# A change to a kernel

A Trainium2 kernel in raw Bass. Each change is traced through the code before it is run; then its result is given, and at the end why.

## The inputs

From the reference program:

~~~python
D_MODEL = 1024
BATCH = 1
SEQ = 256
DEPTH = 4
CTX_LEN = 256
GRID_W = 64
N_MIXERS = 3
EPS = 1e-6
NA_HEADS = 16
NA_HEAD_DIM = D_MODEL // NA_HEADS
NA_KH = 8
NA_KW = 16
NA_SCALE = NA_HEAD_DIM ** -0.5
RET_HEADS = 4
RET_QK_DIM = D_MODEL // RET_HEADS
RET_V_DIM = 2 * D_MODEL // RET_HEADS
RET_CHUNK = 128
ROPE_BASE = 10000.0
CONV_WIDTH = 31
FFN_HIDDEN = 2816
FFN_CONV_WIDTH = 3
N_NA_LAYERS = (DEPTH + 2) // 3
N_RET_LAYERS = (DEPTH + 1) // 3
N_CONV_LAYERS = DEPTH // 3
kernel_name = 'hybrid_na_retnet_conformer_dit'
F32 = jnp.float32
_drawn_inputs = setup_inputs
def setup_inputs(seed: int = 0) -> dict:
    key = jax.random.key(seed)
    ks = iter(jax.random.split(key, 48))
    D = D_MODEL
    def nrm(shape, scale):
        return jax.random.normal(next(ks), shape, F32) * scale
    base_logit = jnp.log(jnp.power(2.0, 5.0 + jnp.arange(RET_HEADS, dtype=F32)) - 1.0)
    return {
        'x': nrm((BATCH, SEQ, D), 1.0),
        'c': nrm((BATCH, D), 1.0),
        'ctx': nrm((BATCH, CTX_LEN, D), 1.0),
        'c_ctx': nrm((D,), 1.0),
        'ada_w': nrm((DEPTH, D, 6 * D), D ** -0.5),
        'ada_b': nrm((DEPTH, 6 * D), 0.02),
        'norm_mix': 1.0 + nrm((DEPTH, D), 0.1),
        'norm_ffn': 1.0 + nrm((DEPTH, D), 0.1),
        'na_w_qkv': nrm((N_NA_LAYERS, D, 3 * D), D ** -0.5),
        'na_w_o': nrm((N_NA_LAYERS, D, D), D ** -0.5),
        'na_q_gain': 1.0 + nrm((N_NA_LAYERS, NA_HEAD_DIM), 0.1),
        'na_k_gain': 1.0 + nrm((N_NA_LAYERS, NA_HEAD_DIM), 0.1),
        'na_rpb': nrm((N_NA_LAYERS, NA_HEADS, 2 * NA_KH - 1, 2 * NA_KW - 1), 0.1),
        'ret_w_q': nrm((N_RET_LAYERS, D, RET_HEADS * RET_QK_DIM), D ** -0.5),
        'ret_w_k': nrm((N_RET_LAYERS, D, RET_HEADS * RET_QK_DIM), D ** -0.5),
        'ret_w_v': nrm((N_RET_LAYERS, D, RET_HEADS * RET_V_DIM), D ** -0.5),
        'ret_w_g': nrm((N_RET_LAYERS, D, RET_HEADS * RET_V_DIM), D ** -0.5),
        'ret_w_o': nrm((N_RET_LAYERS, RET_HEADS * RET_V_DIM, D), (RET_HEADS * RET_V_DIM) ** -0.5),
        'ret_gn_gain': 1.0 + nrm((N_RET_LAYERS, RET_HEADS * RET_V_DIM), 0.1),
        'ret_decay_logit': base_logit + nrm((N_RET_LAYERS, 2, RET_HEADS), 0.1),
        'cv_w_pw1': nrm((N_CONV_LAYERS, D, 2 * D), D ** -0.5),
        'cv_b_pw1': nrm((N_CONV_LAYERS, 2 * D), 0.02),
        'cv_w_dw': nrm((N_CONV_LAYERS, CONV_WIDTH, D), CONV_WIDTH ** -0.5),
        'cv_b_dw': nrm((N_CONV_LAYERS, D), 0.02),
        'cv_ln_g': 1.0 + nrm((N_CONV_LAYERS, D), 0.1),
        'cv_ln_b': nrm((N_CONV_LAYERS, D), 0.02),
        'cv_w_pw2': nrm((N_CONV_LAYERS, D, D), D ** -0.5),
        'cv_b_pw2': nrm((N_CONV_LAYERS, D), 0.02),
        'ffn_w_up': nrm((DEPTH, D, 2 * FFN_HIDDEN), D ** -0.5),
        'ffn_w_dw': nrm((DEPTH, FFN_CONV_WIDTH, FFN_HIDDEN), FFN_CONV_WIDTH ** -0.5),
        'ffn_b_dw': nrm((DEPTH, FFN_HIDDEN), 0.02),
        'ffn_w_down': nrm((DEPTH, FFN_HIDDEN, D), FFN_HIDDEN ** -0.5),
    }
def setup_inputs(seed=0):
    import zlib
    import numpy as np
    out = dict(_drawn_inputs(seed))
    spreads = {}
    factors = {'na_q_gain': 4.091,
     'na_k_gain': 4.361,
     'na_rpb': 8.0,
     'cv_b_pw1': 8.0,
     'cv_b_dw': 8.0,
     'cv_ln_b': 8.0,
     'cv_b_pw2': 6.909,
     'ffn_b_dw': 3.375}
    for name, (base, spread) in spreads.items():
        noise = np.random.default_rng([zlib.crc32(name.encode()), seed]).standard_normal(out[name].shape)
        drawn = base * np.exp(spread * noise) if base else spread * noise
        out[name] = __import__('jax').numpy.asarray(drawn.astype(out[name].dtype))
    for name, factor in factors.items():
        out[name] = (out[name] * factor).astype(out[name].dtype)
    return out
~~~

## The kernel

This version passes the check below. Parts that the changes do not touch are left out, as marked.

~~~python
from contextlib import ExitStack
import numpy as np
import concourse.bass as bass
from concourse import mybir
F32 = mybir.dt.float32
F32R = mybir.dt.float32r
ALU = mybir.AluOpType
ACT = mybir.ActivationFunctionType
AX = mybir.AxisListType.X
P = 128
D = 1024
C = D // P
CTX = 256
SEQ = 256
T = CTX + SEQ
TB = T // P
# ... lines 17 to 20 left out
CT = slice(0, CTX)
XT = slice(CTX, T)
# ... lines 23 to 41 left out
FC = FFN_H // P
DOWN = (8, 8, 6)
SLOTS = 4
# ... lines 45 to 49 left out
FIRST_BANKS = (5, 6, 6, 4)
ADA_QK = 4
ADA_FIRST = ADA_START + ADA_QK
# ... lines 53 to 63 stand in the diff
FAR = 1e30
class Step:
    def __init__(self, first, per=0, i=0):
        self.first, self.per, self.i = first, per, i
        self.slot = first % SLOTS
        self.n = first + per * i
        self.lap = first // SLOTS + (per // SLOTS) * i
    def ahead(self, k):
        return Step(self.first + k, self.per, self.i)
def plan():
    group, tile, ready, cond = 0, 0, 0, 0
    layers = []
    for layer in range(DEPTH):
        p = {"mix": group, "mix_tile": tile, "mix_ready": ready}
        ready += 2 * C
        if layer % 3 == 0:
# ... lines 80 to 83 left out
            group, tile = p["o"] + 8, tile + 32
        elif layer % 3 == 1:
# ... lines 86 to 88 left out
            group, tile = p["o"] + 16, tile + 56
        else:
# ... lines 91 to 93 left out
            group, tile = p["o"] + 8, tile + 24
# ... lines 95 to 106 left out
        group, tile = p["down"] + C * len(DOWN), tile + 2 * FC + C
# ... lines 108 to 110 left out
class Heads:
    def __init__(self, layer):
        self.last = layer == DEPTH - 1
        self.blocks = (2, 3) if self.last else (0, 1, 2, 3)
        self.units = [(i, par, b) for i in range(C) for b in self.blocks for par in range(2)]
        self.n = len(self.units)
# ... lines 117 to 129 stand in the diff
        return sum(b < 2 for _, _, b in self.units[:n + 1])
def bodies(engine, count, unroll=False):
    if unroll:
        yield from range(count)
    else:
        with engine.Fori(0, count) as i:
            yield i
# ... lines 137 to 141 left out
def build(nc, x, ada, weights, ada_in, ada_bias, gain, na_gain, rpb, na_mask, rope, decay, dist, gn_gain,
# ... lines 143 to 145 left out
    with ctx:
        def sb(name, shape, dt=F32):
            return ctx.enter_context(nc.sbuf_tensor(name, shape, dt))
        def sem(name):
            return ctx.enter_context(nc.semaphore(name))
        X = sb("X", [P, C, T])
        Hhi = sb("Hhi", [P, C, T], F32R)
        Hlo = sb("Hlo", [P, C, T], F32R)
        Whi = sb("Whi", [P, SLOTS, GROUP], F32R)
        with nc.sbuf_tensor("raw", [P, SLOTS, GROUP], F32) as raw:
            pass
        Wlo = sb("Wlo", [P, SLOTS, GROUP], F32R)
        with nc.sbuf_tensor("scores_lo", [P, 6, T], F32R) as scores_lo:
            pass
        hb = sb("hb", [P, 2, T])
# ... lines 161 to 192 left out
        def region(*tensors):
            with ExitStack() as stack:
                return [stack.enter_context(nc.sbuf_tensor(n, s, dt)) for n, s, dt in tensors]
# ... lines 196 to 198 left out
        ada_raw, = region(("ada_raw", [P, 16, GROUP], F32))
        Ghi, Glo = region(("Ghi", [P, FC, T], F32R), ("Glo", [P, FC, T], F32R))
        _, first_squares = region(("first_skip", [P, 16 * GROUP], F32), ("first_squares", [P, C, T], F32))
        rows = hb[:, 0, :]
        cfull = hb[:, 1, 0:2 * C].rearrange("p (c s) -> p c s", s=2)
        _, ada_ring = region(("ada_skip", [P, MIXER], F32), ("ada_ring", [P, 4, GROUP], F32))
# ... lines 205 to 210 stand in the diff
        rel = rel_flat[:, CTX:].rearrange("p (h a k) -> p h a k", h=NA_HEADS, a=6)
        _, narrow_pT = region(
            ("narrow_skip", [P, 2 * C * T + TB * D + CTX + NA_HEADS * 6 * GRID_W + 2 * TB * CTX], F32),
            ("narrow_pT", [P, 2, 2, CTX], F32))
        _, rel_in = region(("na_qk", [P, 2 * C * T], F32), ("rel_in", [P, NA_HEADS // 2 * 6, GRID_W], F32))
        _, na_sq, na_root = region(("na_skip", [P, 2 * C * T + TB * D + CTX + NA_HEADS * 6 * GRID_W], F32),
# ... lines 217 to 230 left out
        U, Uhi, Ulo, odd, Wc, glu_s, Dhi, Dlo, w_hi, w_lo, one_d, pooled, products = region(
            ("U", [P, 2, 2, CTX + 2 * CONV_PAD], F32), ("Uhi", [P, 2, 2, CTX + 2 * CONV_PAD], F32R),
            ("Ulo", [P, 2, 2, CTX + 2 * CONV_PAD], F32R), ("odd", [P, 2, T], F32), ("Wc", [P, C, T], F32),
            ("glu_s", [P, 2, T], F32), ("Dhi", [P, 2, PE_TAPS, P], F32R), ("Dlo", [P, 2, PE_TAPS, P], F32R),
            ("w_hi", [P, C, PE_TAPS], F32R), ("w_lo", [P, C, PE_TAPS], F32R), ("one_d", [P, P], F32),
            ("pooled", [P, 2, T], F32), ("products", [P, PRODUCTS, T], F32))
        bank = [ctx.enter_context(nc.psum_tensor(f"bank{b}", [P, 512], F32)) for b in range(8)]
        first_ada = [sem(f"first_ada{s}") for s in range(16)]
# ... lines 239 to 244 stand in the diff
        cond_weighed = sem("cond_weighed")
        cond_scaled = sem("cond_scaled")
        cond_summed = sem("cond_summed")
# ... lines 248 to 253 left out
        lo_split = sem("lo_split")
        weights_used = sem("weights_used")
        tile_free = sem("tile_free")
# ... lines 257 to 280 left out
        h_ready = sem("h_ready")
# ... lines 282 to 350 left out
        FREE0 = 4
# ... lines 352 to 396 left out
        def _(sp):
# ... lines 398 to 418 left out
            for layer, p in enumerate(layers):
# ... lines 420 to 423 left out
                done = SLOTS * (ADA_QK - 1) if layer == 0 else 0
# ... lines 425 to 432 left out
        def _(pool):
# ... lines 434 to 456 left out
            def pairs_staged(layer):
# ... lines 458 to 462 left out
                for half in range(2):
                    if half:
                        pool.wait_ge(rel_ready, 2 * j + 1)
                    for par in range(2):
                        for a in range(6):
                            at = (j * NA_HEADS + some * half) * RPB_H * RPB_W + (a + 5 - par) * RPB_W - 48
                            src = bass.AP(rpb.tensor, at, [[1, GRID_W], [RPB_H * RPB_W, some], [1, GRID_W]])
                            dst = rel_in[:, :, :].rearrange("p (h a) k -> p h a k", a=6)
# ... lines 471 to 502 left out
                    out_tile = p["mix_tile"] + 24
# ... lines 504 to 520 left out
                    out_tile = p["mix_tile"] + 48
# ... lines 522 to 542 left out
                    out_tile = p["mix_tile"] + 16
# ... lines 544 to 551 left out
        def _(pe):
            t = nc.tensor
            def idle_products(count, b=7):
                for n in range(count):
                    t.transpose(bank[b][:, 0:P], ident[:, :], ident[:, :])
# ... lines 557 to 560 left out
            def three_moving(dst, st, w, hi, lo, start, stop):
                t.matmul(dst, hi, Whi[:, st.slot, w], start=start, stop=False)
                t.matmul(dst, lo, Whi[:, st.slot, w], start=False, stop=False)
                return t.matmul(dst, hi, Wlo[:, st.slot, w], start=False, stop=stop)
            def tile(index, static, groups, hi, lo, tok, ready=None):
                pe.wait_ge(tile_free, index + 1)
                dst, k, count = bank[static % 4], 0, sum(n for _, n in groups)
                for st, n in groups:
                    pe.wait_ge(lo_split, st.n + 1)
                    for q in range(n):
                        if ready:
                            pe.wait_ge(ready[0], ready[1] + k + 1)
                        last = three(dst[:, tok], st, slice(P * q, P * q + P), hi[:, k, tok], lo[:, k, tok],
                                     k == 0, k == count - 1)
                        k += 1
                    last.then_inc(weights_used, 1)
# ... lines 577 to 614 left out
            def last_halves(index, tiles, groups, hi, lo, r):
                for m in tiles:
                    pe.wait_ge(tile_free, index + m + 1)
                    k, count = 0, sum(n for _, n in groups[m])
                    for st, n in groups[m]:
                        pe.wait_ge(lo_split, st.n + 1)
                        for q in range(n):
                            last = three(bank[m][:, CT], st, slice(P * q, P * q + P), hi[:, k, CT], lo[:, k, CT],
                                         k == 0, k == count - 1)
                            k += 1
                    last.then_inc(ctx_made, 1)
                done = 0
                for m in tiles:
                    k = 0
                    for st, n in groups[m]:
                        for q in range(n):
                            if done == 5:
                                norm_sum(r, CT)
                            if done == 10:
                                norm_spread(r, CT)
                            last = three(bank[9 - m][:, XT], st, slice(P * q, P * q + P), hi[:, k, XT],
                                         lo[:, k, XT], k == 0, k == count - 1)
                            k, done = k + 1, done + 1
                        last.then_inc(weights_used, 1)
# ... lines 639 to 652 left out
            def norm_sum(r, tok):
                pe.wait_ge(sum_step, sum_first(r + 1) - (2 if tok == CT and HALVED[r] == 2 else 0))
# ... lines 655 to 663 left out
            def first_norm_sum():
                for n, (done, c) in enumerate(((first_added, 3), (first_added_too, 7))):
                    pe.wait_ge(done, 3)
# ... lines 667 to 680 left out
            def first_tile(step, m, chunks):
                pe.wait_ge(lo_split, step.n + 1)
                for k in chunks:
                    pe.wait_ge(h_ready, 2 * k + 2)
                    last = three(bank[m][:, :], step, slice(P * k, P * k + P), Hhi[:, k, :], Hlo[:, k, :],
                                 k == 0, k == C - 1)
                    if k == C - 1:
                        last.then_inc(weights_used, 1)
            def first_tiles(p, steps):
                pe.wait_ge(tile_free, p["mix_tile"] + 4)
# ... lines 691 to 709 left out
            def tokens_major(first, count, tile0):
                for i, peeled_off in peeled(pe, count // 2):
                    for y in range(2):
                        for b in range(TB):
                            if not peeled_off:
                                pe.wait_ge(tile_free, tile0 + b + 1 + TB * (y - 1) + 2 * TB * i)
                            elif V_BANKS[y][b] < 4:
                                pe.wait_ge(tile_free, tile0 + V_BANKS[y][b] + 1)
                        for quarter in range(4):
                            st = Step(first + 4 * y + quarter, 8, i)
                            pe.wait_ge(lo_split, st.n + 1)
                            for q in range(2):
                                k = 2 * quarter + q
                                for b in range(TB):
                                    tk = slice(P * b, P * b + P)
# ... lines 725 to 730 stand in the diff
                qk0 = 2 * C * j
                def head_sum(k_static, k, tok):
                    pe.wait_ge(qk_squared, qk0 + k + 1)
                    t.matmul(bank[4 + k_static % 2][:, tok], one_head[:, :], na_sq[:, k_static % 2, tok],
                             start=True, stop=True).then_inc(qk_summed, 1)
                for nth, tok in ((0, ALL), (1, XT if last_layer else ALL)):
                    for i, first in ((0, True), (1, False)) if layer == 0 else peeled(pe, 2):
# ... lines 738 to 749 left out
                            three_tiles(p["mix_tile"], steps[:3], p["mix_ready"], 2 * layer)
# ... lines 751 to 753 left out
                                tile(p["mix_tile"] + k, m, [(steps[m], C)], Hhi, Hlo, tok)
# ... lines 755 to 757 left out
                                ada_slice(n)
                            if layer == 0 and n < ADA_QK and m == 3:
                                ada_cols(ADA_START + n)
# ... lines 761 to 768 stand in the diff
                    half = slice(64 * par, 64 * par + 64)
                    if n >= 4:
                        pe.wait_ge(exped, h.u0 + n - 3)
# ... lines 772 to 778 left out
                def turn(n):
                    i, par, b = h.units[n]
# ... lines 781 to 789 left out
                    last.then_inc(p_turned, 1)
                def attend(n):
# ... lines 792 to 829 stand in the diff
                        three_tiles(p["mix_tile"], [Step(p["mix"] + m) for m in range(3)], p["mix_ready"], 2)
                    for m in range(3 if first else 0, 4):
                        tile(p["mix_tile"] + m + 4 * i, m, [(Step(p["mix"] + m, 4, i), C)], Hhi, Hlo, ALL)
                tokens_major(p["v"], 4, p["mix_tile"] + 16)
                pe.wait_ge(rope_step, 17)
                def scores(h):
                    for kb in range(TB):
                        if h and kb < 3:
                            pe.wait_ge(weighted, 3 * (h - 1) + kb + 1)
                        elif h == 0 and kb in (0, 2):
                            pe.wait_ge(tile_free, FREE0 + p["mix_tile"] + (28 if kb == 0 else 29))
                        dst = bank[kb][:, :] if kb < 2 else bank[2][:, CTX * (kb - 2):CTX * (kb - 1)]
# ... lines 842 to 846 left out
                def mix_values(h):
                    for kb in range(TB):
                        pe.wait_ge(score_lo, 3 * h + min(kb, 2) + 1)
                        for b in range(0 if kb < 2 else 2, TB):
                            if h and kb == 0:
                                pe.wait_ge(gn_done, TB * (h - 1) + b + 1)
                            if h == 0 and kb == 0 and b == 0:
                                pe.wait_ge(tile_free, FREE0 + p["mix_tile"] + 32)
# ... lines 855 to 870 left out
                            tile(p["mix_tile"] + 32 + m, m, [(Step(p["g"] + m), C)], Hhi, Hlo, ALL)
                    mix_values(h)
                tile(p["mix_tile"] + 34, 2, [(Step(p["g"] + 2), C)], Hhi, Hlo, ALL)
# ... lines 874 to 882 left out
                        tile(p["mix_tile"] + 32 + m + 4 * i, m, [(Step(p["g"] + m, 4, i), C)], Hhi, Hlo, ALL)
                groups = [[(Step(p["o"] + 2 * m), 8), (Step(p["o"] + 2 * m + 1), 8)] for m in range(C)]
                for m in range(C - 1):
                    tile(p["mix_tile"] + 48 + m, m, groups[m], Yhi, Ylo, ALL,
                         (tile_free, FREE0 + p["mix_tile"] + 32) if m == 0 else None)
                last_halves(p["mix_tile"] + 52, (3,), groups[4:], Yhi, Ylo, 3)
            def conv(p):
# ... lines 890 to 892 left out
                        three_tiles(p["mix_tile"], steps + [steps[1].ahead(1)], p["mix_ready"], 4)
                    else:
                        for m in range(1 if c == 1 else 0, 2):
                            tile(p["mix_tile"] + 2 * c + m, 2 * c + m, [(steps[m], C)], Hhi, Hlo, ALL)
                def taps_of(c):
# ... lines 898 to 902 left out
                    for n, tap in enumerate(pe_taps):
                        window = slice(tap, tap + CTX)
                        hi, lo = Uhi[:, k, :, window], Ulo[:, k, :, window]
                        dst = bank[6 + k][:, :].rearrange("p (s n) -> p s n", s=2)
# ... lines 907 to 947 left out
                groups = [[(Step(p["o"] + m), C)] for m in range(C)]
                for i, first in ((0, True), (1, False)):
                    if first:
                        two_tiles(p["mix_tile"] + 16, [Step(p["o"] + m) for m in range(2)], ALL, p["o_ready"])
                    for m in range(2 if first else 0, 4 if first else 2):
                        tile(p["mix_tile"] + 16 + m + 4 * i, m, groups[m if first else 4 + m], Hhi, Hlo, ALL)
                last_halves(p["mix_tile"] + 20, (2, 3), groups[4:], Hhi, Hlo, 5)
            def ffn(layer, p):
# ... lines 956 to 972 left out
                groups = [[(Step(p["down"] + 3 * m + q), DOWN[q]) for q in range(3)] for m in range(C)]
# ... lines 974 to 1004 left out
        def _(act):
            a = nc.scalar
            def split_group(st):
                act.wait_ge(raw_loaded[st.slot], 16 * (st.lap + 1))
                a.activation(Whi[:, st.slot, :], raw[:, st.slot, :], ACT.Copy).then_inc(hi_split, 1)
            def split(st):
                st = st.ahead(LEAD)
                if not isinstance(st.n, int) or st.n < n_groups:
                    split_group(st)
            def load_weights(n, per=0, i=0):
                act.dma_start(cond_w[:, n % COND_SLOTS, :], ada[4 * ADA_FIRST + n + per * i, :, :])\
                    .then_inc(cond_loaded[n % COND_SLOTS], 16)
            def sum_products(n, per=0, i=0):
                nth = shared_before(n)
                act.wait_ge(cond_scaled, nth + 1 + per * i)
                w = cond_w[:, n % COND_SLOTS, :]
                a.activation(w, w, ACT.Copy, accum_out=cond_sum[:, n % COND_SLOTS, 0:1]).then_inc(cond_summed, 1)
            def reload(n, end, per=0, i=0):
                if n + COND_SLOTS < end:
                    if shared(n):
                        act.wait_ge(cond_summed, shared_before(n) + 1 + per * i)
                    else:
                        act.wait_ge(cond_weighed, weighed(n) + per * i)
                    load_weights(n + COND_SLOTS, per, i)
            def square_last(r, tok):
                if tok == CT:
                    act.wait_ge(ctx_added, ctx_first(r + 1))
                else:
                    act.wait_ge(tile_free, FREE0 + residual_end(r))
# ... lines 1034 to 1039 left out
            def high(r, half, first, end):
                k0 = 2 * C * r + (C * half if r < 2 * DEPTH - 1 else 0)
                hs = XT if half else CT
# ... lines 1043 to 1065 left out
            def na(layer, p):
                j = layer // 3
                last_layer = layer == DEPTH - 1
                qk0 = 2 * C * j
                def root_of(k_static, k, tok):
# ... lines 1071 to 1081 stand in the diff
                    for i in bodies(act, 2, layer == 0):
                        for m in range(4):
                            k = 8 * nth + m + 4 * i
                            st = Step(p["mix"] + 8 * nth + m, 4, i)
                            act.wait_ge(weights_used, st.n + 1)
# ... lines 1087 to 1091 left out
                        root_of(3, 8 * nth + 3 + 4 * i, tok)
                if layer == 0:
                    act.wait_ge(ada_used, ADA_QK)
# ... lines 1095 to 1115 stand in the diff
                    act.wait_ge(p_turned, h.u0 + n + 1)
                    before = n // 4 - (4 if last_layer else 2)
                    if before >= 0:
                        act.wait_ge(attended, h.u0 // 4 + before + 1)
                    a.activation(wide_pT[:, h.parity(i), par, :, P * (b - 2):P * (b - 1)],
                                 bank[4 + n % 2][:, :].rearrange("p (k q) -> p k q", q=P), ACT.Copy)\
                        .then_inc(wide_copied, 1)
                def exponentials(n):
                    i, par, b = h.units[n]
                    keys = CT if b < 2 else ALL
                    act.wait_ge(peaked, h.u0 + n + 1)
                    if n >= 6:
                        act.wait_ge(p_turned, h.u0 + n - 5)
                    a.activation(prob[n % 6][:, keys], bank[n % 4][:, keys], ACT.Exp, bias=peak[:, n % 4:n % 4 + 1],
                                 scale=1.0 if b < 2 else -1.0, accum_out=psum_p[:, n // 2 % 4, par:par + 1]).then_inc(exped, 1)
# ... lines 1131 to 1139 stand in the diff
                        if 0 <= n - 6 < h.n and h.units[n - 6][2] >= 2:
# ... lines 1141 to 1151 stand in the diff
                    if layer == 0 and m:
                        for n in in_out(m - 1):
                            reload(n, p["cond_end"])
            def retention(p):
                act.wait_ge(weights_used, p["mix"])
# ... lines 1157 to 1165 left out
                for i in bodies(act, 2):
                    for y in range(2):
                        for quarter in range(4):
                            split(Step(p["v"] + 4 * y + quarter, 8, i))
                        act.wait_ge(weights_used, Step(p["v"] + 4 * y + 3, 8, i).n + 1)
# ... lines 1171 to 1179 left out
                def high_scores(h):
                    act.wait_ge(ret_scored, 3 * h + 3)
                    for b in range(3):
                        act.wait_ge(weighted, 3 * h + b + 1)
                        a.activation(Ahi[h][b], A[h % 2][b], ACT.Copy).then_inc(score_hi, 1)
# ... lines 1185 to 1197 left out
                for c in range(RET_VC):
                    act.wait_ge(gn_turned, c + 1)
                    a.activation(OT[:, c, :], bank[4 + c % 4][:, :], ACT.Copy).then_inc(ot_copied, 1)
                a.preload_act_table(ACT.Silu)
                for i, first in peeled(act, 4):
                    for m in range(4):
                        st = Step(p["g"] + m, 4, i)
                        act.wait_ge(weights_used, st.n + 1)
# ... lines 1206 to 1209 left out
                        a.activation(Yhi[:, m + 4 * i, :], ring[m], ACT.Copy).then_inc(y_hi, 1)
# ... lines 1211 to 1235 left out
                    act.wait_ge(tile_free, FREE0 + p["mix_tile"] + 2 * c + 1)
# ... lines 1237 to 1349 left out
        def _(dve):
# ... lines 1351 to 1355 left out
            def split(st):
                st = st.ahead(LEAD)
                if not isinstance(st.n, int) or st.n < n_groups:
                    split_group(st)
            mod_slices = mod[:, :, :, :].rearrange("p l c s -> p (l c) s")
            bias_slices = bias_ada[:, :, :].rearrange("p l c -> p (l c)")
            def weigh(n, scratch, per=0, i=0, follows=True):
                slot = n % COND_SLOTS
                dve.wait_ge(cond_loaded[slot], 16 * (n // COND_SLOTS + 1) + 16 * (per // COND_SLOTS) * i)
                if follows:
                    cond_store(n - COND_SLOTS, per, i)
                    dve.wait_ge(mod_ready, 4 * ADA_FIRST + n - COND_SLOTS + 1 + per * i)
                w = cond_w[:, slot, :]
                first = weighed(n - 1) if n else 0
                for q, r in enumerate((1,) if shared(n) else (0, 1)):
                    if first + q:
                        dve.wait_ge(cond_weighed, first + q + per * i)
                    last = v.scalar_tensor_tensor(scratch, w, 1.0, cond[:, r, :],
                                                  ALU.mult, ALU.mult, accum_out=cond_sum[:, slot, r:r + 1])
                    last.then_inc(cond_weighed, 1)
# ... lines 1376 to 1417 left out
            def normed_chunks(r, half, first, end):
                layer, part = r // 2, r % 2
                hs = XT if half else CT
# ... lines 1421 to 1446 left out
            def first_scale(half, done):
                at = slice(4 * half, 4 * half + 4)
                dve.wait_ge(mod_ready, 8 * (half + 1))
                v.scalar_tensor_tensor(scale[:, 0, at, :], mod[:, 0, C + 4 * half:C + 4 * half + 4, :], 1.0,
                                       gains[:, 0, 0, at].unsqueeze(2).to_broadcast([P, 4, 2]),
                                       ALU.add, ALU.mult).then_inc(done, 1)
                dve.wait_ge(done, 1)
            def first_chunks(first, end, splits):
                def low(n):
                    c, half = divmod(n, 2)
                    hs = XT if half else CT
                    dve.wait_ge(h_hi, n + 1)
                    v.scalar_tensor_tensor(Hlo[:, c, hs], ring[n % 4][:, hs], mod[:, 0, c, half:half + 1],
                                           Hhi[:, c, hs].bitcast(F32), ALU.add, ALU.subtract).then_inc(h_ready, 1)
                for c in range(first, end):
                    for half, hs in halves(ALL):
                        n = 2 * c + half
                        if n >= 4:
                            dve.wait_ge(h_ready, n - 3)
                        v.scalar_tensor_tensor(ring[n % 4][:, hs], X[:, c, hs], scale[:, 0, c, half:half + 1],
                                               spread_bank(0, ALL)[:, hs], ALU.mult, ALU.mult).then_inc(norm_scaled, 1)
# ... lines 1468 to 1472 left out
            def norm_halves(r, tiles, add_half, following):
# ... lines 1474 to 1480 left out
                if len(tiles) == 2:
                    dve.wait_ge(weights_used, following[0].n + 1)
# ... lines 1483 to 1486 left out
                dve.wait_ge(weights_used, following[1].n + 1)
# ... lines 1488 to 1493 left out
            def add_half(layer, part):
                def add(m, src, half, hs, done):
                    v.scalar_tensor_tensor(X[:, m, hs], src[:, hs], mod[:, layer % 2, C * (3 * part + 2) + m, half:half + 1],
                                           X[:, m, hs], ALU.mult, ALU.add).then_inc(done, 1)
                return add
            def residual(layer, part, src, m, tok):
# ... lines 1500 to 1502 left out
                last.then_inc(tile_free, 1)
            def projected(layer, part, first, stride, tok, hosted, end=0):
# ... lines 1505 to 1507 left out
                for m in range(whole):
# ... lines 1509 to 1513 left out
                    dve.wait_ge(weights_used, st.ahead(stride - 1).n + 1)
                    residual(layer, part, bank[m % 4], m, tok)
                    split(st.ahead(stride - 1))
                    for n in hosted(stride * m + stride - 1):
                        weigh(n, hb[:, :, :].rearrange("p k t -> p (k t)"))
                if end:
                    cond_flush(end)
                if whole < C:
                    for q in range(stride * (C - whole) - 2):
# ... lines 1523 to 1545 stand in the diff
                qk0 = 2 * C * j
                for nth, tok in ((0, ALL), (1, XT if last_layer else ALL)):
                    part = 1 - nth
                    def normed(m, k, i, tok):
# ... lines 1550 to 1552 left out
                        v.scalar_tensor_tensor(QK[:, C * part + m + 4 * i, tok], bank[m][:, tok],
                                               qk_gain[:, j, part:part + 1],
                                               na_root[:, m, tok], ALU.mult, ALU.mult).then_inc(tile_free, 1)
                    for i in bodies(dve, 2, layer == 0):
                        n = 2 * nth + i if layer == 0 else ADA_QK
                        for m in range(4):
# ... lines 1559 to 1563 left out
                            if m:
                                normed(m - 1, k - 1, i, tok)
                            if layer or k:
# ... lines 1567 to 1575 stand in the diff
                    keys = CT if b < 2 else ALL
                    dve.wait_ge(scored, h.u0 + n + 1)
                    if b >= 2:
                        at = CTX + (2 * i + par) * 6 * GRID_W + (2 * GRID_W if b == 2 else 0)
                        bias = bass.AP(rel_flat[:, :].tensor, rel_flat[:, :].offset,
# ... lines 1581 to 1592 left out
                def scale_wide(s):
                    if h.units[2 * s][2] >= 2:
                        dve.wait_ge(inverted, h.u0 // 2 + s + 1)
                        for par in range(2):
                            p = prob[(2 * s + par) % 6]
                            v.tensor_scalar(p, p, rinv[:, s % 4, par:par + 1], None, ALU.mult).then_inc(wide_scaled, 1)
                def copy_turned(n):
                    i, par, b = h.units[n]
# ... lines 1601 to 1603 left out
                    v.tensor_copy(narrow_pT[:, par, :, P * b:P * b + P],
                                  bank[4 + n % 2][:, CT].rearrange("p (k q) -> p k q", q=P)).then_inc(narrow_copied, 1)
                def out_low(n):
# ... lines 1607 to 1613 stand in the diff
                    if 2 * s < h.n:
                        peaks(2 * s)
# ... lines 1616 to 1620 left out
                        if 0 <= n < h.n and h.units[n][2] < 2:
                            copy_turned(n)
                    if 0 < s <= h.n // 2:
# ... lines 1624 to 1633 stand in the diff
            def retention(p):
                cos, sin = cos_sin[:, 0, :], cos_sin[:, 1, :]
                dve.wait_ge(cos_loaded, 32)
# ... lines 1637 to 1644 left out
                for i in bodies(dve, 4):
                    for k in range(2):
                        split(Step(p["mix"] + 2 * k, 4, i))
                        st = Step(p["mix"] + 2 * k + 1, 4, i)
                        dve.wait_ge(weights_used, st.n + 1)
# ... lines 1650 to 1654 left out
                        v.tensor_copy(QKr[:, j, CT], first[:, CT]).then_inc(tile_free, 1)
                        v.tensor_tensor(rope_t[:, 2, :], second[:, XT], sin, ALU.mult)
                        v.tensor_tensor(rope_t[:, 3, :], second[:, XT], cos, ALU.mult)
                        v.tensor_copy(QKr[:, j + 1, CT], second[:, CT]).then_inc(tile_free, 1)
                        dve.wait_ge(tile_free, FREE0 + p["mix_tile"] + 2 * k + 2 + 4 * i)
# ... lines 1660 to 1664 left out
                for i in bodies(dve, 2):
                    for y in range(2):
                        for quarter in range(4):
                            split(Step(p["v"] + 4 * y + quarter, 8, i))
                        for b in range(TB):
                            dve.wait_ge(ret_v_hi, TB * y + b + 1 + 2 * TB * i)
                            at = bass.ts(2 * i + y, 512)
                            v.tensor_tensor(Vlo[:, b, at], bank[V_BANKS[y][b]][:, :], Vhi[:, b, at].bitcast(F32),
                                            ALU.subtract).then_inc(tile_free, 1)
# ... lines 1674 to 1715 left out
            def conv(p):
# ... lines 1717 to 1732 left out
                for c in range(C):
# ... lines 1734 to 1741 left out
                    dve.wait_ge(tile_free, FREE0 + p["mix_tile"] + 2 * c + 1)
                    dve.sem_inc(tile_free, 1)
                    done = (len(taps) + 1) * c
# ... lines 1745 to 1793 left out
                    dve.wait_ge(tile_free, FREE0 + p["mix_tile"] + 16 + c - 1)
# ... lines 1795 to 1805 left out
                        dve.wait_ge(tile_free, FREE0 + p["mix_tile"] + 16 + c - 1)
# ... lines 1807 to 1891 left out
    for layer in range(DEPTH):
# ... lines 1893 to 1967 left out
~~~

## The check

Each version is built for the chip and then run in the instruction-level simulator with its race detector on. The run must end, and the outputs must be finite and agree with the reference within bounds. A version can fail by a data race, a semaphore race, a deadlock, NaN or inf, wrong values, a read of memory that it has not written, or a refusal by the build. The simulator fills memory that was never written with NaN and refuses most reads of bytes that still belong to an earlier tile.

## Change 1, to the kernel above

~~~diff
--- before.py
+++ after.py
@@ -53,11 +53,10 @@
 QUAD = P // 4
 COND_SLOTS = 3
 PER_LAP = 3
-IN_V = 8
-V_LATE = 2
-LATE_SPLITS = (5, 9)
+IN_V = 4
+OUT_SPLITS = ((17, 19, 21), (13, 14, 15))
 IN_HEADS = 0
-IN_O = ()
+IN_O = (0, 1, 3, 4)
 IN_DOWN = ((0, 0, 1, 1) + tuple(range(2, 21)), tuple(g for g in range(20) if g % 4 != 3))
 HALVED = (0, 2, 1, 1, 1, 2, 1, 0)
 V_BANKS = (6, 7, 0, 1), (2, 3, 4, 5)
@@ -117,13 +116,19 @@
         self.u0 = 8 * C if self.last else 0
         self.wide0 = 4 * C if self.last else 0
         per = 2 * len(self.blocks)
+        self.fill = (3, 3, 2) * TB if self.last else (3, 3, 2) + (2,) * 12
+        self.filled = [sum(self.fill[:s]) for s in range(len(self.fill) + 1)]
+        self.splits = OUT_SPLITS[self.last]
         self.ends = {n: (n // per, 0 if n % 8 == 3 and not self.last else 1) for n in range(3, self.n, 4)}
     def group(self, n):
         return n // 4
     def parity(self, i):
         return i % 2 if self.last else 0
-    def out_bank(self, i, stream):
-        return 6 + (i % 2 if self.last else stream)
+    def items(self, s):
+        return range(self.filled[s], self.filled[s + 1]) if s < len(self.fill) else range(0)
+    def block_after(self, s):
+        done = self.filled[s] if 0 < s < len(self.filled) else 0
+        return done // C - 1 if done and done % C == 0 else None
     def wide(self, n):
         return self.wide0 + sum(b >= 2 for _, _, b in self.units[:n + 1])
     def narrow(self, n):
@@ -205,6 +210,8 @@
         _, cond_w = region(("cond_skip", [P, 2 * FC * T], F32), ("cond_w", [P, COND_SLOTS, GROUP], F32))
         _, cond = region(("cond_in_skip", [P, RETENTION], F32), ("cond", [P, 2, D], F32))
         _, cos_sin = region(("cos_skip", [P, 2 * C * T + 2 * TB * D], F32), ("cos_sin", [P, 2, SEQ], F32))
+        Out, = region(("Out", [P, 2 * C, T], F32R))
+        Ohi, Olo = Out[:, 0:C, :], Out[:, C:2 * C, :]
         QK, V, rel_flat, wide_pT = region(
             ("QK", [P, 2 * C, T], F32), ("V", [P, TB, D], F32), ("rel", [P, CTX + NA_HEADS * 6 * GRID_W], F32),
             ("wide_pT", [P, 2, 2, TB, CTX], F32))
@@ -239,6 +246,7 @@
         ada_loaded = [sem(f"ada_loaded{s}") for s in range(4)]
         ada_used = sem("ada_used")
         v_made = sem("v_made")
+        v_block = sem("v_block")
         cond_spread = sem("cond_spread")
         cond_ready = sem("cond_ready")
         cond_loaded = [sem(f"cond_loaded{s}") for s in range(COND_SLOTS)]
@@ -725,6 +733,20 @@
                                     last = three_moving(bank[V_BANKS[y][b]][:, :], st, slice(512 * q, 512 * q + 512),
                                                         Hhi[:, k, tk], Hlo[:, k, tk], k == 0, k == C - 1)
                             last.then_inc(weights_used, 1)
+            def values_early(first, tile0):
+                for b in range(TB):
+                    if V_BANKS[0][b] < 4:
+                        pe.wait_ge(tile_free, tile0 + V_BANKS[0][b] + 1)
+                for quarter in range(4):
+                    st = Step(first + quarter)
+                    pe.wait_ge(lo_split, st.n + 1)
+                    for q in range(2):
+                        k = 2 * quarter + q
+                        for b in range(TB):
+                            tk = slice(P * b, P * b + P)
+                            last = three_moving(bank[V_BANKS[0][b]][:, :], st, slice(512 * q, 512 * q + 512),
+                                                Hhi[:, k, tk], Hlo[:, k, tk], k == 0, k == C - 1)
+                    last.then_inc(weights_used, 1)
             def na(layer, p):
                 j = layer // 3
                 last_layer = layer == DEPTH - 1
@@ -761,8 +783,23 @@
                         head_sum(3, 8 * nth + 3 + 4 * i, tok)
                 if layer == 0:
                     pe.wait_ge(mod_ready, 4 * ADA_FIRST)
-                tokens_major(p["v"], 2, p["mix_tile"] + 16)
+                values_early(p["v"], p["mix_tile"] + 16)
                 h = Heads(layer)
+                v0 = (TB + 2) * j
+                def late_values(n):
+                    b, k = divmod(n, C)
+                    st = Step(p["v"] + 4 + k // 2)
+                    if b == 0:
+                        pe.wait_ge(lo_split, st.n + 1)
+                    elif k == 0:
+                        pe.wait_ge(v_made, v0 + 2 + b)
+                    tk = slice(P * b, P * b + P)
+                    last = three_moving(bank[7][:, :], st, slice(512 * (k % 2), 512 * (k % 2) + 512),
+                                        Hhi[:, k, tk], Hlo[:, k, tk], k == 0, k == C - 1)
+                    if k == C - 1:
+                        last.then_inc(v_block, 1)
+                    if b == TB - 1 and k % 2:
+                        t.nop().then_inc(weights_used, 1)
                 def scores(n):
                     i, par, b = h.units[n]
                     keys = CT if b < 2 else ALL
@@ -792,38 +829,41 @@
                     i, stream = h.ends[n]
                     copies(n - 1)
                     copies(n)
-                    if h.group(n) >= 2:
-                        pe.wait_ge(h_ready, p["o_ready"] + h.group(n) - 1)
+                    if h.group(n) >= 1:
+                        pe.wait_ge(h_ready, p["o_ready"] + h.group(n))
+                    if i >= C // 2:
+                        pe.wait_ge(v_made, v0 + 2 + TB)
                     turned = wide_pT[:, h.parity(i), :, :, :] if stream else narrow_pT
                     n_keys = TB if stream else 2
                     for kb in range(n_keys):
                         for par in range(2):
-                            last = t.matmul(bank[h.out_bank(i, stream)][64 * par:64 * par + 64, 0:CTX],
+                            last = t.matmul(bank[6][64 * par:64 * par + 64, 0:CTX],
                                             V[:, kb, NA_HD * (2 * i + par):NA_HD * (2 * i + par + 1)],
                                             turned[:, par, kb, :], start=kb == 0, stop=kb == n_keys - 1)
                     last.then_inc(attended, 1)
                 for s in range(h.n // 2 + 4):
                     if s == 0:
                         pe.wait_ge(tile_free, FREE0 + p["mix_tile"] + 2 * C + TB)
-                    if s == 1:
-                        pe.wait_ge(tile_free, FREE0 + p["mix_tile"] + 2 * C + 2 * TB)
                     for n in (2 * s, 2 * s + 1):
                         if n < h.n:
                             scores(n)
-                    if s < 4:
-                        idle_products(16 if s == 3 else 5)
+                    items = h.items(s)
+                    for n in items[:1]:
+                        late_values(n)
                     for n in (2 * s - 6, 2 * s - 5):
                         if 0 <= n < h.n:
                             turn(n)
+                    for n in items[1:]:
+                        late_values(n)
                     if 2 * s - 7 in h.ends:
                         attend(2 * s - 7)
                 tok = XT if last_layer else ALL
                 pe.wait_ge(h_ready, p["o_ready"] + (C if last_layer else 2 * C))
                 groups = [[(Step(p["o"] + m), C)] for m in range(C)]
                 for m in range(C if last_layer else C - 2):
-                    tile(p["mix_tile"] + 24 + m, m, groups[m], Hhi, Hlo, tok)
+                    tile(p["mix_tile"] + 24 + m, m, groups[m], Ohi, Olo, tok)
                 if not last_layer:
-                    last_halves(p["mix_tile"] + 28, (2, 3), groups[4:], Hhi, Hlo, 1)
+                    last_halves(p["mix_tile"] + 28, (2, 3), groups[4:], Ohi, Olo, 1)
             def retention(p):
                 for i, first in peeled(pe, 4):
                     if first:
@@ -1071,11 +1111,13 @@
                     act.wait_ge(qk_summed, qk0 + k + 1)
                     a.activation(na_root[:, k_static % 4, tok], bank[4 + k_static % 2][:, tok], ACT.Sqrt,
                                  bias=eps[:, :], scale=1.0 / NA_HD).then_inc(qk_root, 1)
-                def evict_v(y):
-                    act.wait_ge(weights_used, p["v"] + 4 * y + 4)
+                def evict_early():
+                    act.wait_ge(weights_used, p["v"] + 4)
                     for b in range(2, TB):
-                        a.activation(V[:, b, 512 * y:512 * (y + 1)], bank[V_BANKS[y][b]][:, :], ACT.Copy)\
-                            .then_inc(v_made, 1)
+                        a.activation(V[:, b, 0:512], bank[V_BANKS[0][b]][:, :], ACT.Copy).then_inc(v_made, 1)
+                def evict_late(b):
+                    act.wait_ge(v_block, TB * j + b + 1)
+                    a.activation(V[:, b, 512:1024], bank[7][:, :], ACT.Copy).then_inc(v_made, 1)
                 if layer:
                     a.preload_act_table(ACT.Sqrt)
                 for nth, tok in ((0, ALL), (1, XT if last_layer else ALL)):
@@ -1095,21 +1137,16 @@
                     for n in range(COND_SLOTS):
                         load_weights(n)
                 a.preload_act_table(ACT.Exp)
-                late = V_LATE if layer == 0 else 0
-                for q in range(8 - late):
+                for q in range(4):
                     split(Step(p["v"] + q))
-                    if layer == 0 and q == 5:
-                        evict_v(0)
                     if layer == 0 and q:
                         sum_products(q - 1)
                         reload(q - 1, p["cond_end"])
-                    if layer and q in (5, 7):
-                        evict_v(q // 2 - 2)
-                if late:
-                    sum_products(7 - late)
-                    reload(7 - late, p["cond_end"])
+                evict_early()
+                split(Step(p["v"] + 4))
                 if layer == 0:
-                    evict_v(1)
+                    sum_products(3)
+                    reload(3, p["cond_end"])
                 h = Heads(layer)
                 def copy_turned(n):
                     i, par, b = h.units[n]
@@ -1131,9 +1168,11 @@
                 def out_high(n):
                     i, stream = h.ends[n]
                     act.wait_ge(attended, h.u0 // 4 + n // 4 + 1)
-                    a.activation(Hhi[:, i, XT if stream else CT], bank[h.out_bank(i, stream)][:, 0:CTX], ACT.Copy)\
+                    a.activation(Ohi[:, i, XT if stream else CT], bank[6][:, 0:CTX], ACT.Copy)\
                         .then_inc(h_hi, 1)
                 for s in range(h.n // 2 + 5):
+                    if h.block_after(s) is not None:
+                        evict_late(h.block_after(s))
                     for n in (2 * s, 2 * s + 1):
                         if n < h.n:
                             exponentials(n)
@@ -1141,11 +1180,8 @@
                             copy_turned(n - 6)
                     if 2 * s - 9 in h.ends:
                         out_high(2 * s - 9)
-                    if s < late:
-                        sum_products(8 - late + s)
-                        reload(8 - late + s, p["cond_end"])
-                    if s in LATE_SPLITS[:late]:
-                        split(Step(p["v"] + 8 - late + LATE_SPLITS.index(s)))
+                    if s in h.splits:
+                        split(Step(p["v"] + 5 + h.splits.index(s)))
                 a.preload_act_table(ACT.Sqrt)
                 for m in range(C if last_layer else C - 2):
                     split(Step(p["o"] + m))
@@ -1523,23 +1559,17 @@
                         split(Step(first + stride * whole + q))
                     norm_halves(r, tuple(range(whole, C)), add_half(layer, part),
                                 [Step(first + stride * C - 2 + n) for n in range(2)])
-            def tokens_major(first, count, dst, hosts=False, late=0, shared_from=None):
-                for i in bodies(dve, count // 2):
-                    for y in range(2):
-                        for quarter in range(4 - late * y):
-                            split(Step(first + 4 * y + quarter, 8, i))
-                            if hosts:
-                                weigh(4 * y + quarter, hb[:, :, :].rearrange("p k t -> p (k t)"),
-                                      follows=4 * y + quarter >= COND_SLOTS)
-                        if y and late:
-                            weigh(8 - late, hb[:, :, :].rearrange("p k t -> p (k t)"))
-                        dve.wait_ge(weights_used, Step(first + 4 * y + 3, 8, i).n + 1)
-                        for b in range(TB if shared_from is None else 2):
-                            v.tensor_copy(dst[:, b, bass.ts(2 * i + y, 512)], bank[V_BANKS[y][b]][:, :])\
-                                .then_inc(tile_free, 1)
-                        if shared_from is not None:
-                            dve.wait_ge(v_made, shared_from + 2 * y + 2)
-                            dve.sem_inc(tile_free, 2)
+            def values_early(first, hosts, made):
+                for quarter in range(4):
+                    split(Step(first + quarter))
+                    if hosts:
+                        weigh(quarter, hb[:, :, :].rearrange("p k t -> p (k t)"), follows=quarter >= COND_SLOTS)
+                dve.wait_ge(weights_used, first + 4)
+                for b in range(2):
+                    v.tensor_copy(V[:, b, 0:512], bank[V_BANKS[0][b]][:, :]).then_inc(tile_free, 1)
+                dve.wait_ge(v_made, made + 2)
+                dve.sem_inc(tile_free, 2)
+                split(Step(first + 4))
             def na(layer, p):
                 j = layer // 3
                 last_layer = layer == DEPTH - 1
@@ -1567,9 +1597,9 @@
                                 split(Step(p["mix"] + 8 * nth + m, 4, i))
                         normed(3, 8 * nth + 3 + 4 * i, i, tok)
                 dve.wait_ge(rel_ready, 2 * j + 2)
-                late = V_LATE if layer == 0 else 0
                 v.memset(rel_flat[:, 0:CTX], 0.0).then_inc(biased, 1)
-                tokens_major(p["v"], 2, V, layer == 0, late, 4 * j)
+                v0 = (TB + 2) * j
+                values_early(p["v"], layer == 0, v0)
                 h = Heads(layer)
                 def peaks(n):
                     i, par, b = h.units[n]
@@ -1607,7 +1637,7 @@
                     i, stream = h.ends[n]
                     hs = XT if stream else CT
                     dve.wait_ge(h_hi, p["o_ready"] + n // 4 + 1)
-                    v.tensor_tensor(Hlo[:, i, hs], bank[h.out_bank(i, stream)][:, 0:CTX], Hhi[:, i, hs].bitcast(F32),
+                    v.tensor_tensor(Olo[:, i, hs], bank[6][:, 0:CTX], Ohi[:, i, hs].bitcast(F32),
                                     ALU.subtract).then_inc(h_ready, 1)
                 dve.wait_ge(biased, j + 1)
                 for s in range(h.n // 2 + 5):
@@ -1624,10 +1654,10 @@
                         scale_wide(s - 1)
                     if 2 * s - 9 in h.ends:
                         out_low(2 * s - 9)
-                    if s < late - 1:
-                        weigh(9 - late + s, narrow_pT[:, :, :, :].rearrange("p a b c -> p (a b c)"))
-                    if s - 1 in LATE_SPLITS[:late]:
-                        split(Step(p["v"] + 8 - late + LATE_SPLITS.index(s - 1)))
+                    if s - 1 in h.splits:
+                        split(Step(p["v"] + 5 + h.splits.index(s - 1)))
+                dve.wait_ge(v_made, v0 + 2 + TB)
+                dve.sem_inc(tile_free, TB)
                 tok = XT if last_layer else ALL
                 projected(layer, 0, p["o"], 1, tok, in_out if layer == 0 else lambda m: (),
                           0 if layer else IN_V + IN_HEADS + len(IN_O))
~~~

### Trace

1. Hunks, in order.
 - Constants: `IN_V` 8→4, `IN_O` becomes four entries, and `OUT_SPLITS` replaces `LATE_SPLITS`.
 - `Heads`: `fill`, `filled`, `items` and `block_after` are added; `out_bank` goes.
 - `Out`, `Ohi`, `Olo`: laid at the region base, where `QK` lies.
 - `v_block` semaphore is added.
 - PE: `values_early`, `late_values` (bank 7), `attend` on bank 6 only, output tiles read `Ohi`/`Olo`.
 - ACT: `evict_early`, `evict_late`, `out_high` into `Ohi`, moved splits.
 - DVE: `values_early`, `out_low` into `Olo`, moved splits, a `sem_inc(tile_free, TB)` after the heads.

2. Constants. The total 8+0+0 equals 4+0+4, so `IN_V + IN_HEADS + len(IN_O)` stays 8. ACT now sums n=0..2 in the q loop and n=3 after `split(Step(p["v"] + 4))`. Those reloads fetch 3, 4, 5 and 6. Entries 4..7 are hosted by m = 0, 1, 3, 4, and the ACT loop with `in_out(m - 1)` for m up to 5 covers m-1 = 0..4. The definitions of `shared` and `in_out` are left out, so nothing is concluded from them.

3. `Out` over `QK`. `Out` is 16·512·4 = 32768 bytes, exactly the size of `QK` at the same base. Does `Olo[:, i, CT]` destroy keys of chunk i still wanted by units b=2,3? For i=0 the context group ends at n=3. `attend(3)` is at s=5, after PE issued scores 0..11. Matmuls complete in program order, as the Trainium skill's TensorE page states. ACT waits `attended` before `Ohi`, and DVE waits `h_hi` before `Olo`. Chunk 0's scores (n=0..7) are therefore finished. A middle chunk i=4 has n=35 at s=21, with scores through 43 issued against a need of 39. In the last layer n=3 closes i=0 entirely. The overlay holds.

4. Output reads. Other layers write both streams before `h_ready >= o_ready + 2C`. The last layer writes XT only and reads `tok = XT`. Every byte read through `Ohi`/`Olo` has been written under that name, and both are F32R as before.

5. Bank 6 shared by both streams. Group g now waits `h_ready >= o_ready + g`, so group g-1's low part has been read. Does this close a cycle? `attend(g)` runs at s=2g+5, `out_low(g)` at DVE s=2g+6, and `attend(g+1)` at PE s=2g+7. DVE needs peaks from scores that PE issues at s=2g+6 and turns from the same step, all earlier in PE order. No cycle.

6. Early values. Banks are 6, 7, 0, 1. Waits for banks 0 and 1 are `tile0 + 1` and `tile0 + 2`, meaning 13 and 14 query/key tiles freed with FREE0 = 4. DVE copies banks 6 and 7 (two increments), then waits `v_made >= 6j + 2` and adds two, giving 20 tiles. PE's s=0 wait is FREE0 + mix_tile + 16 + 4 = 20 tiles, so banks 0, 1, 6, 7 are clear before scores and block 0.

7. Late values, non-last layer: `filled` = 0, 3, 6, 8, 10, ... , 32. Block 0 ends at PE s=2, blocks 1, 2, 3 at s=6, 10, 14. ACT evicts at s=3, 7, 11, 15. Block 1's first item, n=8 at PE s=3, waits `v_made >= v0 + 3`, supplied by ACT at the top of s=3. Last layer: 0, 3, 6, 8, 11, 14, 16, ... gives evictions at s=3, 6, 9, 12. Six `v_made` per layer agrees with `v0 = (TB + 2) * j`; four `v_block` agrees with `TB * j`.

8. Late half used by `attend`. Chunks i≥4 read columns 512 and above and wait `v_made >= v0 + 6`. First such attend: s=21, or n=19 at s=13 in the last layer. Both follow the last eviction.

9. Splits. `LEAD` is left out. The pre-loop `split(v+4)` plus three `OUT_SPLITS` entries fit a lead of three: groups v+3..v+7 before the heads, then o, o+1, o+2. Those need releases at n=25, 27, 29, which PE issues at s=11..13, before ACT s=17, 19, 21. In the last layer they come at s=9, 10, 10, before 13, 14, 15. No deadlock follows from the printed lines.

10. `tile_free`. The heads end with `sem_inc(tile_free, TB)` after `v_made >= v0 + 6`, making 24, which matches `p["mix_tile"] + 24`.

11. Release of the late weights. The line is `t.nop().then_inc(weights_used, 1)`, taken at b=3 for k=1, 3, 5, 7. Items n=25, 27, 29, 31 read slots of v+4..v+7. The last matmul of `three_moving` reads `Wlo[:, st.slot, w]`. Every other visible release hangs on the matmul: `last.then_inc(weights_used, 1)`. For k=1, 3, 5 the matmul here carries no increment; at k=7 it carries `v_block` instead.

12. Does the nop's increment imply that the matmul has finished reading? The Trainium skill's PSUM page describes exactly this pair, a matmul followed by a nop that increments a semaphore. It calls it unsafe: a nop is run by the sequencer, which waits only for earlier instructions to be dispatched. The queue holds 64 entries, so the nop can fire with several matmuls behind it still in flight. TensorE's completion order covers matmuls, not a nop.

13. What follows the release? `weights_used` guards slot reuse. `raw` has the same shape as `Wlo`, is entered and left just before it, and so has the same bytes. When n=25's nop fires, `weights_used` reaches v+5 and group o may be loaded into slot (v+4)%4 through `raw`, over `Wlo`. The loading lines are left out, but ACT's `split_group` waits only `raw_loaded` before writing `Whi[:, st.slot, :]`, so the reload must rest on this count.

14. Could another wait order that reuse? For n=25 and 27 no completion increment stands between the matmul and the nop; `v_block` for block 3 comes only at n=31. ACT's split at s=17 comes after `evict_late(3)` at s=15, so the `Whi` write is ordered by `v_block`. The DMA into `raw` runs on another queue and no printed line makes it wait for `v_block`. The access pair left open is the PE read of `Wlo` against the DMA write of `raw`.

15. Weighing. Overlay, bank 6, bank 7 and the counts close on printed waits. The one unclosed place is the nop release, met first in layer 0 at s=11 with group o. The forecast is a data race on the weight slot. The doubt is whether the simulator treats that nop as following matmul completion.

Verdict before the run: it fails with a data race (chance of passing: 42 in 100).

### Result

The version failed with a data race.

~~~text
RaceCondition: Single-core race (core 0)
WRITE(raw) without proper synchronization with prior op READ(Wlo) which is PE instruction #822, but this WRITE is only synchronized with PE instructions through #817. The current op is SDMA packets on HWDGE queue of SP (qSPDynamicHW) engines 0,1,2,3,4,5,6,7,8,9,10,11,12,13,14,15 (#59 on engine 0).
Prior Instruction I-2474 :  PE Matmult out=[dt.float32@bank7_set:[[512, 128], [1, 512]]] in=[dt.float32r@Wlo_set:[[4096, 128], [1, 512]], dt.float32r@Hhi_set+384:[[4096, 128], [1, 128]]] start_tensor_calc=False stop_tensor_calc=False tile_size=(128, 128) tile_position=(0, 0) 
Current Instruction I-155 :  SP DMACopy out=[dt.float32@raw_set:[[4096, 128], [1, 1024]], R64[SP_bcreg0_lo:SP_bcreg0_hi]] in=[dt.float32@in_weights_set:R[SP_tmp_153][[1024, 128], [1, 1024]], R64[SP_bcreg0_lo:SP_bcreg0_hi]] queue=qSPDynamicHW mode=Copy oob_is_err=True cce_op=AluOpType.bypass single_packet=False ant_dge_precooked=True  update:S[raw_loaded0]+=16
~~~

## Trying a fix

Step 12 found it. `Hhi_set+384` and `bank7` identify #822 as item n=24 of layer 0, block 3, `k` = 0; the SP write to `raw` is ordered only through #817. Each late release must ride on the matmul that ends its group, n=31 included.

~~~diff
--- before.py
+++ after.py
@@ -797,8 +797,8 @@
                     last = three_moving(bank[7][:, :], st, slice(512 * (k % 2), 512 * (k % 2) + 512),
                                         Hhi[:, k, tk], Hlo[:, k, tk], k == 0, k == C - 1)
-                    if k == C - 1:
+                    if b == TB - 1 and k % 2:
+                        last.then_inc(weights_used, 1)
+                    elif k == C - 1:
                         last.then_inc(v_block, 1)
-                    if b == TB - 1 and k % 2:
-                        t.nop().then_inc(weights_used, 1)
                 def scores(n):
                     i, par, b = h.units[n]
@@ -1117,5 +1117,8 @@
                         a.activation(V[:, b, 0:512], bank[V_BANKS[0][b]][:, :], ACT.Copy).then_inc(v_made, 1)
                 def evict_late(b):
-                    act.wait_ge(v_block, TB * j + b + 1)
+                    if b < TB - 1:
+                        act.wait_ge(v_block, (TB - 1) * j + b + 1)
+                    else:
+                        act.wait_ge(weights_used, p["v"] + 8)
                     a.activation(V[:, b, 512:1024], bank[7][:, :], ACT.Copy).then_inc(v_made, 1)
                 if layer:
~~~

Each release now follows the matmul that ends its group, and matmuls complete in order, so n=24 is covered. Block 3 no longer raises `v_block`: three increments per layer match `(TB - 1) * j`, and its eviction waits for `weights_used` to reach `p["v"] + 8`, the count n=31 supplies. Later releases follow that wait through `v_made` and `attend`. The remaining risk is a second fault in left-out loading or conditioning lines, or in the `Out` overlay. Chance of passing: 77 in 100.

The patched version passed the check.

The pass confirms that both hunks together close the race; neither ran alone, and no chip ran the patched version. It cures the fault: all four late releases ride on matmuls. Only `v_block`'s fourth count per layer goes. "must ride" is too strong: a release after a completed wait on `v_block` would also serve n=31. "layer 0" is likely; the message prints no layer.

## Why change 1 failed

A buffer's release has to show that its last reader completed. By the Trainium skill's PSUM page, a nop's increment shows only that earlier instructions were dispatched. Before the change, `tokens_major` released each late group with `last.then_inc(weights_used, 1)` on the matmul itself, and in-order completion covered the earlier reads. A chip would be exposed too: the same page says such an increment can fire while the matmul is in flight.

The trace in hindsight. The forecast was right, at 42 in 100 for passing. Steps 11 to 14 decided it and hold: the bare nop, the page's warning, the shared bytes and the missing order for the DMA. Step 14 looked at n=25 and 27; the reported read is n=24's, released by the same nop as n=25. The result settles step 15's doubt: the checker does not take the nop as matmul completion. Step 9 rested on the unseen `LEAD`, steps 2 and 13 partly on left-out lines. The patched version's pass showed no second fault.

To carry over. When a change moves a buffer's release from a matmul to a trailing nop, check what completion signal the refilling DMA really waits on: the nop shows dispatch only, so the release belongs on the last matmul that reads the buffer, or on a signal ordered after that matmul's completion, such as a drain's increment.
